# A change to a kernel

A Trainium2 kernel in raw Bass. Each change is traced through the code before it is run; then its result is given, and at the end why.

## The inputs

From the reference program:

~~~python
D_MODEL = 1024
BATCH = 1
SEQ = 256
DEPTH = 1
MIX_WIDTH = D_MODEL
MOBA_HEAD_DIM = 64
MOBA_WIDTH = MIX_WIDTH // 2
MOBA_HEADS = MOBA_WIDTH // MOBA_HEAD_DIM
MOBA_BLOCK = 256
MOBA_TOPK = 3
MOBA_Q_CHUNK = 64
GDN_HEAD_DIM = 128
GDN_WIDTH = MIX_WIDTH - MOBA_WIDTH
GDN_HEADS = GDN_WIDTH // GDN_HEAD_DIM
GDN_CONV = 4
GDN_CHUNK = 64
N_GROUPS = 4
EXPERTS_PER_GROUP = 8
EXPERT_TOPK = 2
EXPERT_FF = D_MODEL // 4
RMS_EPS = 1e-6
IN_SPLITS = (MOBA_WIDTH, MOBA_WIDTH, MOBA_WIDTH, 3 * GDN_WIDTH, GDN_WIDTH, GDN_HEADS, GDN_HEADS)
IN_PROJ_WIDTH = 3 * MOBA_WIDTH + 4 * GDN_WIDTH + 2 * GDN_HEADS
GRID_W = 64
CTX_LEN = 256
HEAD_DIM = 64
A_HEADS = 8
A_KV_HEADS = 2
A_WINDOW = 128
A_BLOCK = 128
B_HEADS = 8
NA_MAX_KH = 8
NA_KW = 16
NA_ROW_BLOCK = 2
A_WIDTH = A_HEADS * HEAD_DIM
A_KV_WIDTH = A_KV_HEADS * HEAD_DIM
B_WIDTH = B_HEADS * HEAD_DIM
MIX_WIDTH_2 = A_WIDTH + B_WIDTH
IN_COLS = A_WIDTH + 2 * A_KV_WIDTH + 3 * B_WIDTH
N_MOD = 6
ROPE_BASE = 10000.0
EPS = 1e-6
def setup_inputs(seed=0):
    out = dict(first_inputs(seed))
    for name, value in second_inputs(seed + 1).items():
        if name != "x":
            out[name + "_2"] = value
    return out
def setup_inputs(seed=0):
    import zlib
    import numpy as np
    out = dict(_drawn_inputs(seed))
    spreads = {}
    factors = {'gdn_norm': 3.549,
     'final_norm': 2.919,
     'b_mod_2': 3.455,
     'norm1_g_2': 6.725,
     'qn_a_2': 8.0,
     'kn_a_2': 8.0,
     'sink_a_2': 8.0,
     'qn_b_2': 8.0,
     'kn_b_2': 8.0,
     'rpb_b_2': 25.646,
     'on_a_2': 13.955,
     'on_b_2': 19.901,
     'norm2_g_2': 3.933}
    for name, (base, spread) in spreads.items():
        noise = np.random.default_rng([zlib.crc32(name.encode()), seed]).standard_normal(out[name].shape)
        drawn = base * np.exp(spread * noise) if base else spread * noise
        out[name] = __import__('jax').numpy.asarray(drawn.astype(out[name].dtype))
    for name, factor in factors.items():
        out[name] = (out[name] * factor).astype(out[name].dtype)
    return out
~~~

## The kernel

This version passes the check below. Parts that the changes do not touch are left out, as marked.

~~~python
from contextlib import ExitStack
import concourse.bass as bass
import numpy as np
from concourse import mybir
F32 = mybir.dt.float32
F32R = mybir.dt.float32r
I32 = mybir.dt.int32
ALU = mybir.AluOpType
ACT = mybir.ActivationFunctionType
AX = mybir.AxisListType.X
P = 128
T = 256
# ... lines 13 to 17 left out
HB = 64
BIG = 1e30
MH, MD = 8, 64
GH, GD = 4, 128
# ... lines 22 to 24 left out
NG, EG, NE, FF = 4, 8, 32, 256
NR = NG + NE
SLOTS = 32
EPG = P // SLOTS
ROUNDS = T // SLOTS
PASSES = NE // EPG
GRID = 64
AH, BH, HD = 8, 8, 64
# ... lines 33 to 46 left out
def constants():
    cols, at = [], {}
    def put(name, a):
        full = np.zeros((P, a.shape[1]), np.float32)
        full[:a.shape[0]] = a
        at[name] = (sum(c.shape[1] for c in cols), a.shape[1])
        cols.append(full)
    i = np.arange(P)
    put("ident", np.eye(P))
    put("neghalf", np.full((P, 16), -0.5))
    put("ident_blocks", np.tile(np.eye(HB), (2, 1)))
    put("upto", (i[:, None] <= i[None, :]).astype(np.float64))
    put("before", (i[:, None] < i[None, :]).astype(np.float64))
    put("ones", np.ones((P, P)))
    put("future", np.where(i[None, :] < i[:, None], BIG, 0.0))
    key = np.arange(T)
    put("causal", np.concatenate([np.where(i[None, :] > i[:, None], -BIG, 0.0),
                                  np.where(key[None, :] > P + i[:, None], -BIG, 0.0)], 1))
    half = np.arange(HB)
    for n in range(LEVELS - 1):
        b = 1 << n
        block = ((half[:, None] // (2 * b) == half[None, :] // (2 * b)) & (half[:, None] // b % 2 == 0)
                 & (half[None, :] // b % 2 == 1))
        put(f"level{n}", np.tile(block.astype(np.float64), (2, 1)))
    put("slots", np.tile(np.tile(np.arange(SLOTS), EPG)[None], (P, 1)))
    put("sum2", np.stack([(i % 32 == 0), (i % 32 == 1)], 1).astype(np.float64))
    put("sumrow", np.tile((i % 32 == 0)[:, None], (1, P)).astype(np.float64))
    q = np.arange(T)
# ... lines 75 to 81 stand in the diff
    ok = ok.reshape(T // GRID, GRID, T)[:, ::-1].reshape(T, T)
    flip = np.kron(np.eye(P // GRID), np.eye(GRID)[::-1])
    put("flip", flip)
    put("columns", np.where(ok, 0.0, -BIG).reshape(NB, P, T).transpose(1, 0, 2).reshape(P, NB * T))
    inv = (1.0 / (np.float32(10000.0) ** (np.arange(16, dtype=np.float32) / np.float32(16)))).astype(np.float32)
    ang = lambda pos: pos.astype(np.float32)[:, None] * inv[None]
    r, c = ang(q // GRID), ang(q % GRID)
    cos = np.concatenate([np.cos(r), np.cos(r), np.cos(c), np.cos(c)], 1)
    sin = np.concatenate([-np.sin(r), np.sin(r), -np.sin(c), np.sin(c)], 1)
    put("cos", cos.reshape(NB, P, HD).transpose(1, 0, 2).reshape(P, NB * HD))
    put("sin", sin.reshape(NB, P, HD).transpose(1, 0, 2).reshape(P, NB * HD))
    put("tie", np.tile(np.concatenate([np.arange(NG, 0, -1), np.arange(EG, 0, -1)])[None], (P, 1)))
    put("epsq", np.full((P, 1), GD * EPS))
    put("epsk", np.full((P, 1), EPS))
    return np.ascontiguousarray(np.concatenate(cols, 1).astype(np.float32)), at
ROWS = {}
# ... lines 98 to 103 left out
def two_blocks(nc, consts, where, i, out):
    with ExitStack() as ctx:
        def sb(name, shape, dt=F32):
            return ctx.enter_context(nc.sbuf_tensor(name, shape, dt))
        def sem(name):
            return ctx.enter_context(nc.semaphore(name))
        C = sb("consts", [P, consts.shape[1]])
        def c(name):
            a, n = where[name]
            return C[:, a:a + n]
# ... lines 114 to 118 left out
        for group in ((("hidden_parts", 2048, [P, 2, 2, 512]), ("unit_parts0", 8192, [P, 2, SLOT]),
# ... lines 120 to 127 left out
            with ExitStack() as place:
                for name, first, shape in group:
                    if first > end:
                        place.enter_context(nc.sbuf_tensor(f"before_{name}", [P, first - end], F32))
# ... lines 132 to 145 left out
        sink = sb("sinks", [P, AH])
        brow = sb("bmod_rows", [6 * KD, P])
        bcol = sb("bmod_cols", [P, 6 * KD])
        col = sb("small", [P, 512])
        csil = sb("silu_cols", [P, KD, 32])
        xjunk = sb("square_junk", [P, 2, 512])
        def ar(a, *dims):
            n = int(np.prod(dims))
            v = arena[:, a:a + n]
            if len(dims) == 1:
                return v
            names = "abcd"[:len(dims)]
            return v.rearrange(f"p ({' '.join(names)}) -> p {' '.join(names)}", **dict(zip(names[1:], dims[1:])))
# ... lines 159 to 191 left out
        first_places = {5: (ar(14848, 2, 512), ar(15872, 2, 512)), 6: (ar(20004, 2, 512), ar(21028, 2, 512)),
                        7: (ar(13312, 2, 512), ar(25636, 2, 512))}
        hTx = ar(0, KD, T)
        E2, PT2 = ar(24740, 4, 512), ar(22052, 4, 512)
        sqo, sqs = ar(4096, 2, 4, P), ar(5120, 4, P)
        oT, h3T = ar(2048, KD, T), ar(0, KD, T)
        hnx = ar(4096, NB, D)
# ... lines 199 to 206 stand in the diff
        fhid, fsg = ar(6144, 2, 512), ar(7168, 2, 512)
        tabs = ar(13824, 4, NB, HD)
        grows = ar(17444, NB, 512)
        PSV = [ctx.enter_context(nc.psum_tensor(f"psv{n}", [P, 512], F32)) for n in range(3)]
        PSA = [ctx.enter_context(nc.psum_tensor(f"psa{n}", [P, 512], F32)) for n in range(3)]
        PSX = [ctx.enter_context(nc.psum_tensor(f"psx{n}", [P, 512], F32)) for n in range(2)]
        rpb_pad = nc.dram_tensor("rpb_pad", (BH, 1024), F32, kind="Internal").ap()
        out_sum_ready, out_sum_added = sem("out_sum_ready"), sem("out_sum_added")
        tokens_gained = sem("tokens_gained")
        route_gained, logits_ready = map(sem, ("route_gained", "logits_ready"))
        halves_scaled, parts_squared = sem("halves_scaled"), sem("parts_squared")
        s_ident, s_const, s_gain, s_gate, s_rows, s_small, s_wr = map(sem, ("s_ident", "s_const", "s_gain", "s_gate", "s_rows", "s_small", "s_wr"))
        s_x = [sem(f"s_x{b}") for b in range(NB)]
        s_ctx, s_fin_bc, s_ffn_bc, s_out = map(sem, ("s_ctx", "s_fin_bc", "s_ffn_bc", "s_out"))
        s_pad0, s_pad1, s_pad2, s_bias_rows, bias_done = map(sem, ("s_pad0", "s_pad1", "s_pad2", "s_bias_rows", "bias_done"))
        v_ready, v_free, a_ready, a_free = map(sem, ("v_ready", "v_free", "a_ready", "a_free"))
        mod_ready, mod_copied = sem("mod_ready"), sem("mod_copied")
        power_req, power_done, dve_chain, act_chain = map(sem, ("power_req", "power_done", "dve_chain", "act_chain"))
        moe_unit_used, moe_onehots_picked = sem("moe_unit_used"), sem("moe_onehots_picked")
        ctx_landed, ctx_ready, ctx_copied = map(sem, ("ctx_landed", "ctx_ready", "ctx_copied"))
        ctx_a_landed, ctx_a_ready, ctx_a_copied = map(sem, ("ctx_a_landed", "ctx_a_ready", "ctx_a_copied"))
        unit_landed = [sem(f"unit_landed{n}") for n in range(NS)]
        expert_landed = [sem(f"expert_landed{n}") for n in range(MU)]
        first_landed = {n: sem(f"first_landed{n}") for n in first_places}
        squares_done, rows_normed, pad_done, silu_done, conv_done, qk_squares_done, qk_normed = map(
            sem, ("squares_done", "rows_normed", "pad_done", "silu_done", "conv_done", "qk_squares_done", "qk_normed"))
        log_decay_done, decay_rows_done, decay_exp_done, decay_arg_done, decay_done, csil_ready, csil_done, softplus_req, softplus_done = map(
            sem, ("log_decay_done", "decay_rows_done", "decay_exp_done", "decay_arg_done", "decay_done", "csil_ready", "csil_done", "softplus_req",
                  "softplus_done"))
        corner_zeroed, s_swapped = sem("corner_zeroed"), sem("s_swapped")
        level_masked, moba_values_done, moba_values_copied = map(sem, ("level_masked", "moba_values_done", "moba_values_copied"))
        moba_max_done, moba_exp_done, moba_probs_done, delta_out_done, first_block_done = map(
            sem, ("moba_max_done", "moba_exp_done", "moba_probs_done", "delta_out_done", "first_block_done"))
        route_exp_req, route_exp_done, chosen_done, trips_ready = map(
            sem, ("route_exp_req", "route_exp_done", "chosen_done", "trips_ready"))
        moe_onehots_done, moe_tokens_ready, moe_tokens_copied, moe_scatter_ready, moe_scatter_copied, moe_gate_up_done, moe_silu_done, moe_hidden_done, moe_hidden_turned, moe_hidden_copied, moe_down_done, moe_down_copied, moe_sums_ready, moe_sums_added = map(
            sem, ("moe_onehots_done", "moe_tokens_ready", "moe_tokens_copied", "moe_scatter_ready", "moe_scatter_copied", "moe_gate_up_done", "moe_silu_done", "moe_hidden_done", "moe_hidden_turned", "moe_hidden_copied", "moe_down_done",
                  "moe_down_copied", "moe_sums_ready", "moe_sums_added"))
        scores2_done, exps2_done, turned2_done, probs2_copied, heads_squared = map(sem, ("scores2_done", "exps2_done", "turned2_done", "probs2_copied", "heads_squared"))
        upper_done, lower_done, columns_split = map(sem, ("upper_done", "lower_done", "columns_split"))
        gates_projected, gates_copied = sem("gates_projected"), sem("gates_copied")
        in1_upper_done, in1_lower_done = sem("in1_upper_done"), sem("in1_lower_done")
        in2_upper_done, in2_lower_done, in2_unit_used, tokens_upper_done, tokens_split = map(
            sem, ("in2_upper_done", "in2_lower_done", "in2_unit_used", "tokens_upper_done", "tokens_split"))
# ... lines 251 to 258 stand in the diff
            sem, ("mlp_bank_ready", "mlp_down_done", "mlp_gate_done", "mlp_hidden_done", "mlp_sum_done", "result_done"))
        ss = col[:, 0:2]
        rstd = col[:, 4:6]
        both_ss, both_rstd = col[:, 0:4], col[:, 4:8]
        gab = col[:, 8:24].rearrange("p (b n) -> p b n", b=NB)
        beta = col[:, 24:32].rearrange("p (b n) -> p b n", b=NB)
        gl = col[:, 32:40].rearrange("p (b n) -> p b n", b=NB)
        Gc = col[:, 40:48].rearrange("p (b n) -> p b n", b=NB)
        gam = col[:, 48:56].rearrange("p (b n) -> p b n", b=NB)
        bgam = col[:, 56:60]
        nbeta = col[:, 60:68].rearrange("p (b n) -> p b n", b=NB)
        kd_arg, kd = col[:, 68:72], col[:, 72:76]
        gt = col[:, 76:100].rearrange("p (n b k) -> p n b k", n=3, b=NB)
        alog = col[:, 100:104]
        mmax = col[:, 104:108]
        msum = col[:, 108:112]
        minv = col[:, 112:116]
        ssg = col[:, 116:124]
        rsg = col[:, 132:140]
        nm2 = col[:, 144:176]
        rs2 = col[:, 176:208]
        den = col[:, 208:240]
# ... lines 281 to 286 stand in the diff
        gates_row = ar(25264, T)
        part_ss = col[:, 456:464]
        trips_i = sb("trips", [P, 2], I32)
        def slot_of(n):
            return ring[:, n % NS, :]
        pre = []
        def unit512(lst, w, c0, ncols=512):
            kk = SLOT // ncols
            for k0 in range(0, KD, kk):
                lst.append((ncols, w[k0 * P:(k0 + kk) * P, c0:c0 + ncols].rearrange("(k p) n -> p k n", p=P)))
# ... lines 297 to 301 left out
        pre.append((8, w_in[:, 3584:3592].rearrange("(k p) n -> p k n", p=P)))
# ... lines 303 to 323 left out
        mod_bank = PSX[1]
# ... lines 325 to 362 left out
        for n in range(FP):
            unit512(post, wg2, n * 256, 256)
            unit512(post, wu2, n * 256, 256)
            post.append((D, wd2[n * 256:(n + 1) * 256, :].rearrange("(k p) n -> p k n", p=P)))
# ... lines 367 to 371 left out
        NORM_AT = {"kca": (16, 2), "kcb": (0, 8), "ka": (20, 2), "qa": (24, 8), "kb": (40, 8), "qb": (0, 8)}
        NORMED = {"kca": 1, "kcb": 2, "ka": 3, "qa": 4, "kb": 5, "qb": 6}
        SQUARED = {"kca": 1, "kcb": 2, "ka": 3, "qa": 4, "kb": 6, "qb": 8}
        def norm_cols(name):
            first, nh = NORM_AT[name]
            return first, 2 * nh
# ... lines 378 to 382 left out
        def in2_view(v):
            return v.rearrange("p (k n) -> p k n", k=4)
        tiles2 = [(b, kind, h) for b in range(NB) for kind in range(2)
                  for h in (PAIRS_A if kind == 0 else range(8))]
        TB = (PSV[0], PSV[1])
        NT = len(tiles2)
# ... lines 389 to 394 stand in the diff
        def mlp_used(q):
            kind, n = mlp[q]
            return (mlp_down_done, n + 1) if kind == 2 else (mlp_bank_ready, 4 * n + 2 + 2 * kind)
        def mlp_behind(n):
            return [q for q in range(3 * n + 2 if n else 3, 3 * n + 5) if q < len(mlp)]
        block = ctx.enter_context(nc.Block())
        at = {}
        freed, freed2 = [], []
        @block.tensor
        def _(pe):
            def split_product(o, l, r, first, last):
                pe.matmul(o, l[0], r[0], start=first, stop=False)
# ... lines 407 to 421 left out
            def unit(k=1):
                nonlocal nu
                got = []
                for _ in range(k):
                    pe.wait_ge(unit_landed[nu % NS], 16 * (nu // NS + 1))
                    ncols, src = pre[nu]
                    got.append(slot_view(nu, ncols, src))
                    nu += 1
                return got
            ident = c("ident")
# ... lines 432 to 437 left out
            def turn(src):
# ... lines 439 to 457 left out
            pe.transpose(bank[:, 0:KD], rows[0:KD, :], ident[0:KD, 0:KD]).then_inc(v_ready, 1)
# ... lines 459 to 531 left out
            pe.transpose(bank[:, N_ROWS:N_ROWS + 6 * KD], brow[:],
                         ident[0:6 * KD, 0:6 * KD]).then_inc(v_ready, 1)
# ... lines 534 to 648 left out
            def moba_turn(h):
# ... lines 650 to 653 left out
                pe.transpose(bank[:, 2 * P:3 * P], mE[:, h % 2, 2 * P:3 * P], ident).then_inc(v_ready, 1)
# ... lines 655 to 917 left out
            def project_rows(n):
                nonlocal nu2
                banks = []
                for r in range(2):
# ... lines 922 to 939 left out
                    freed2.append(in2_used(u_))
            nt = 0
            def turn_heads(name, src_of, heads):
                nonlocal nt
                pe.wait_ge(qk2_normed, NORMED[name])
                for cp in range(0, len(heads), 2):
# ... lines 946 to 948 left out
                    for m, cc in enumerate(heads[cp:cp + 2]):
                        for b in range(NB):
                            mm = pe.transpose(PSV[nt % 3][:, m * T + b * P:m * T + b * P + P], src_of(b, cc), ident)
# ... lines 952 to 954 left out
            turn_heads("kca", lambda b, cc: cA[:, b, 0:128], [0])
            project_rows(3)
            turn_heads("ka", lambda b, cc: pA[:, b, 512:640], [0])
            turn_heads("kcb", lambda b, cc: cB[:, b, cc * P:(cc + 1) * P], [0, 1, 2, 3])
# ... lines 959 to 963 left out
            turn_heads("qa", lambda b, cc: pA[:, b, cc * P:(cc + 1) * P], [0, 1, 2, 3])
            queries_at = nt
            turn_heads("kb", lambda b, cc: pB[:, b, 512 + cc * P:512 + (cc + 1) * P], [0, 1, 2, 3])
            keys_at = nt
            SB = at["SB"] = (PSA[na % 3], PSA[(na + 2) % 3], PSA[(na + 1) % 3], PSV[2])
            def scores2(p):
                steps = []
                for n in (2 * p, 2 * p + 1):
                    if n >= 4:
                        pe.wait_ge(exps2_done, n - 3)
                    b, kind, h = tiles2[n]
                    if kind == 1 and h == 0:
# ... lines 976 to 1020 stand in the diff
                        vs += [cA[:, m, 128 + HD * (h // 4):128 + HD * (h // 4) + HD] for m in range(2)]
                    else:
                        vs = [pB[:, m, 1024 + h * HD:1024 + (h + 1) * HD] for m in range(2)]
                        vs += [cB[:, m, 512 + h * HD:512 + (h + 1) * HD] for m in range(2)]
                    steps.append([(PSX[n // 8 % 2][r0:r0 + HD, c0:c0 + P], vs[m], PT2[:, n % 4, m * P:(m + 1) * P])
                                  for m in range(4)])
                for m, two in enumerate(zip(*steps)):
                    for o_, l_, r_ in two:
                        mm = pe.matmul(o_, l_, r_, start=(m == 0), stop=(m == 3))
                        if m == 3:
                            mm.then_inc(values2_done, 1)
            out_units = [unit2(nu2 + m) for m in range(4)]
            nu2 += 4
            halves = {(0, 0): (SB[0], SB[1]), (0, 1): (PSV[(nv + 2) % 3], PSV[nv % 3]),
                      (1, 0): (PSV[(nv + 1) % 3], SB[2]), (1, 1): (PSX[0], PSX[1])}
            at["halves"] = halves
            def project_out(b, half, kinds=(0, 1)):
                for kind in kinds:
                    for k in range(4 * kind, 4 * kind + 4):
                        mm = pe.matmul(halves[b, half][kind][:], oT[:, k, b * P:(b + 1) * P],
# ... lines 1041 to 1045 left out
            turn_heads("qb", lambda b, cc: pB[:, b, cc * P:(cc + 1) * P], [0, 1, 2, 3])
            pe.wait_ge(mod_copied, MOD_LAST + 1)
            pe.matmul(PSX[1][:], c("sumrow"), t1, start=True, stop=True).then_inc(last_gate_summed, 1)
            pe.wait_ge(heads_copied, keys_at)
            for p in range(NT // 2 + 2):
                if 0 < p < NT // 2:
                    scores2(p)
                if p == 1:
                    pe.wait_ge(heads_copied, nt)
                if p >= 2:
                    if p == NT // 2 + 1:
                        project_out(0, 0, (1,))
                    values2(p - 2)
# ... lines 1059 to 1074 stand in the diff
            project_out(1, 0)
            freed2.extend([(halves_ready, 6)] * 2)
            pe.wait_ge(rows_normed, 6)
            turn_block(hnx, 0)
            h0_at = nv
            at["h", 0] = na
            pe.wait_ge(power_req, HEAD_POWERS[1])
# ... lines 1082 to 1088 left out
            acc = (PSX[0], PSX[1], fv[0], fa[0])
# ... lines 1090 to 1148 left out
        def _(sp):
# ... lines 1150 to 1158 left out
            for name, src in (("attn", v("attn_norm").rearrange("l (c p) -> (l c) p", p=P)),
# ... lines 1160 to 1169 left out
                r0 = ROWS[name]
                if src.shape[1] == HD:
                    sp.dma_start(rows[r0:r0 + 1, :].rearrange("a (t d) -> a t d", t=2),
                                 src.unsqueeze(1).broadcast_to((1, 2, HD))).then_inc(s_rows, 16)
                    continue
                sp.dma_start(rows[r0:r0 + src.shape[0], :], src).then_inc(s_gain if name == "attn" else s_rows, 16)
# ... lines 1176 to 1181 left out
            sp.dma_start(head4[:, 0, :], v("A_log").broadcast_to((P, 4))).then_inc(s_small, 16)
            sp.dma_start(head4[:, 1, :], v("dt_bias").broadcast_to((P, 4))).then_inc(s_small, 16)
            for n, name in enumerate(("qn_a_2", "kn_a_2", "qn_b_2", "kn_b_2")):
                sp.dma_start(qkn[:, n, :], v(name).broadcast_to((P, HD))).then_inc(s_small, 16)
            sp.dma_start(sink[:], v("sink_a_2").broadcast_to((P, AH))).then_inc(s_small, 16)
            for which in range(2):
                c0 = (2 + 3 * which) * D
                sp.dma_start(gbc[:, which, :], v("b_mod_2")[:, c0:c0 + D].broadcast_to((P, D))).then_inc(s_gate, 16)
# ... lines 1190 to 1279 left out
        def _(act):
            na = 0
            nch = 0
            def link(ins):
                nonlocal nch
                nch += 1
                ins.then_inc(act_chain, 1)
                act.wait_ge(act_chain, nch)
# ... lines 1288 to 1297 left out
            def turned(dst, scale=None, shift=None, pairs=(1, 3)):
                for kp in pairs:
                    bank = a_take()
                    for kk in range(2):
# ... lines 1302 to 1307 left out
                        else:
                            ins = act.activation(dst[:, k, :], b_, ACT.Identity, scale=scale[:, k:k + 1],
                                                 bias=shift[:, k:k + 1])
# ... lines 1311 to 1318 left out
            act.activation(row_parts[:, 0], hT, ACT.Copy).then_inc(in1_upper_done, 1)
            def upper1(j):
# ... lines 1321 to 1324 left out
                act.activation(in1_upper[IN1_UPPER[j]][:], slot_of(n), ACT.Copy).then_inc(in1_upper_done, 1)
            def conv_inputs(n):
                bank = a_take()
                act.activation(convin[:, 2 * n:2 * n + 2, 3:], bank[:].rearrange("p (c t) -> p c t", c=2),
                               ACT.Copy).then_inc(a_free, 1)
# ... lines 1330 to 1335 left out
            def moba_inputs(n):
                bank = a_take()
                act.activation(qk[:, 2 * n:2 * n + 2, :], bank[:].rearrange("p (c t) -> p c t", c=2),
                               ACT.Copy).then_inc(a_free, 1)
# ... lines 1340 to 1347 left out
            act.activation(gate_parts[:, 0].rearrange("p k c -> p (k c)"), slot_of(6)[:, 0:KD * 8],
                           ACT.Copy).then_inc(in1_upper_done, 1)
# ... lines 1350 to 1365 left out
            act.activation(gates_row[0:8, :], PSX[0][0:8, 0:T], ACT.Copy).then_inc(gates_copied, 1)
            act.wait_ge(s_const, 16)
            for n in range(4):
                bank = a_take()
                act.activation(sq[:, 2 * n:2 * n + 2, :], bank[:].rearrange("p (c t) -> p c t", c=2), ACT.Sqrt,
                               scale=(float(GD) if n < 2 else 1.0),
                               bias=(c("epsq") if n < 2 else c("epsk"))).then_inc(a_free, 1)
# ... lines 1373 to 1376 left out
            act.activation(alog[:], head4[:, 0, :], ACT.Exp).then_inc(softplus_done, 1)
# ... lines 1378 to 1386 left out
            def x_mod(n):
# ... lines 1388 to 1390 left out
                act.activation(mod_part(n), mod_bank[:], ACT.Copy).then_inc(mod_copied, 1)
            act.wait_ge(log_decay_done, 2)
            for j in range(2):
                act.dma_start(nbeta_swapped[HB * j:HB * j + HB], col[HB - HB * j:P - HB * j, 60:68]).then_inc(s_swapped, 16)
            act.activation(gam[:], Gc[:], ACT.Exp).then_inc(decay_exp_done, 1)
            act.wait_ge(decay_arg_done, 1)
            act.activation(kd[:], kd_arg[:], ACT.Exp).then_inc(decay_exp_done, 1)
            moba_inputs(3)
            act.activation(DU[:], DU[:], ACT.Exp).then_inc(decay_done, 1)
# ... lines 1400 to 1402 left out
            def level_xy(n):
# ... lines 1404 to 1407 left out
                if n == LEVELS - 1:
                    bank = a_take()
                    act.activation(Y[0:HB].rearrange("p b h j -> p (b h) j")[:, :, HB:P], blocks(bank, NB * GH)[0:HB],
                                   ACT.Copy).then_inc(a_free, 1)
                    return
                for odd in range(2 if n > 0 else 0):
                    bank = a_take()
                    act.activation(every_second(Xc, odd), blocks(bank, 4), ACT.Copy).then_inc(a_free, 1)
                if 0 < n < LEVELS - 2:
                    bank = a_take()
                    act.activation(Yc[:], blocks(bank, NB * GH), ACT.Copy).then_inc(a_free, 1)
                    return
                for odd in range(2):
                    bank = a_take()
                    if n == 0:
                        act.activation(every_second(Yc, odd), blocks(bank, 4), ACT.Copy).then_inc(a_free, 1)
# ... lines 1424 to 1429 left out
            def moba_exp(h):
# ... lines 1431 to 1433 left out
                for b in range(NB):
                    s0, n = b * P, (b + 1) * P
                    ins = act.activation(mE[:, h % 2, s0:s0 + n], mS[:, h % 2, s0:s0 + n], ACT.Exp,
                                         bias=mmax[:, 2 * (h % 2) + b:2 * (h % 2) + b + 1],
                                         accum_out=msum[:, 2 * (h % 2) + b:2 * (h % 2) + b + 1])
                ins.then_inc(moba_exp_done, 1)
            def x_moba(pair):
                act.wait_ge(moba_values_done, 2 * pair + 2)
                act.activation(mixT[:, pair, :], PSX[0][:, 0:T], ACT.Copy).then_inc(moba_values_copied, 1)
# ... lines 1443 to 1454 left out
            act.dma_start(ffn_bc, v("ffn_norm").broadcast_to((P, D))).then_inc(s_ffn_bc, 16)
# ... lines 1456 to 1464 left out
            act.dma_start(fin_bc, v("final_norm").unsqueeze(0).broadcast_to((P, D))).then_inc(s_fin_bc, 16)
# ... lines 1466 to 1474 left out
            def a_out(dsts):
                for dst in dsts:
                    bank = a_take()
                    act.activation(dst, bank[:, 0:dst.shape[1]], ACT.Copy).then_inc(a_free, 1)
            act.wait_ge(s_pad2, 16)
            act.wait_ge(route_exp_req, 1)
            act.activation(rt[:, 136:146], rt[:, 136:146], ACT.Exp).then_inc(route_exp_done, 1)
            mXT, mCT, mG, mHT, mY = PSA[0:2], PSV[0], PSV[1], PSV[2], (PSA[2], PSX[0])
            def context_out(b):
                act.wait_ge(ctx_a_ready, b + 1)
                act.activation(cA[:, b, :], mY[b][:, 0:256], ACT.Copy).then_inc(ctx_a_copied, 1)
            def expert_pass(t, first=False, context=None):
                if not first:
                    act.wait_ge(moe_gate_up_done, t)
                for half in range(2):
                    act.wait_ge(moe_tokens_ready, 2 * t + 1 + half)
                    act.activation(XT[:, 4 * half:4 * half + 4, :], mXT[half][:].rearrange("p (k s) -> p k s", k=4),
                                   ACT.Copy).then_inc(moe_tokens_copied, 1)
                def weights_out():
                    act.wait_ge(moe_scatter_ready, t + 1)
                    act.activation(CT[:], mCT[:, 0:NB * P], ACT.Copy).then_inc(moe_scatter_copied, 1)
# ... lines 1496 to 1505 left out
                def rows_out(half):
                    act.wait_ge(moe_down_done, 2 * t + 1 + half)
                    act.activation(Ysb[:, half, :], mY[half][:], ACT.Copy).then_inc(moe_down_copied, 1)
# ... lines 1509 to 1542 left out
            def upper2(n):
# ... lines 1544 to 1548 left out
                act.activation(in2_place(n)[:], slot_of(NPRE + n), ACT.Copy).then_inc(in2_upper_done, 1)
            def rows_out(n, dsts, squared=None):
                for b, dst in enumerate(dsts):
                    bank = a_take()
                    src = bank[:, 0:dst.shape[1]] if len(dst.shape) == 2 else bank[:].rearrange("p (v c d) -> p v c d", c=4, v=2)
                    act.activation(dst, src, ACT.Copy).then_inc(a_free, 1)
# ... lines 1555 to 1560 left out
            def heads_out(dst, scale=None):
                nonlocal nt
                chunks = dst.shape[1]
                for cp in range(0, chunks, 2):
# ... lines 1565 to 1570 left out
                    else:
                        ins = act.activation(dst[:, cp:cp + w_, :], bank, ACT.Copy, scale=scale)
# ... lines 1573 to 1577 left out
            for b in range(NB):
# ... lines 1579 to 1581 left out
                act.activation(token_parts[:, 0, b], hTx[:, :, b * P:(b + 1) * P], ACT.Copy).then_inc(tokens_upper_done, 1)
# ... lines 1583 to 1589 left out
            for b in range(NB):
                bank = a_take()
                act.activation(pA[:, b, 512:768], bank[:, 0:256], ACT.Copy).then_inc(a_free, 1)
# ... lines 1593 to 1601 left out
            heads_out(kcaT, gain_col("kna"))
            upper2(8)
            rows_out(3, [pB[:, b, 0:512] for b in range(NB)], ("qb", [pB[:, b, 0:512] for b in range(NB)]))
            heads_out(kaT)
            heads_out(kcbT, gain_col("knb"))
            act.wait_ge(qk2_normed, NORMED["qa"])
            x_mod(MOD_LAST)
            act.wait_ge(first_block_done, NB)
# ... lines 1610 to 1647 stand in the diff
                act.wait_ge(unit_landed[(NPRE + u_) % NS], 16 * ((NPRE + u_) // NS + 1))
                if q >= 3:
                    act.wait_ge(*mlp_used(q - 3))
                act.activation(unit_parts[q % 3][:, 0, :], slot_of(NPRE + u_), ACT.Copy).then_inc(upper_done, 1)
            act.wait_ge(values2_done, NT)
            for q in range(3):
                upper(q)
# ... lines 1655 to 1669 left out
        def _(dve):
            nv = nch = nrs = nsq = 0
            vec = nc.vector
            def link(ins):
                nonlocal nch
                nch += 1
                ins.then_inc(dve_chain, 1)
                dve.wait_ge(dve_chain, nch)
# ... lines 1678 to 1682 left out
            def rsqrt(src, dst, n, scale=None):
# ... lines 1684 to 1838 left out
            def level_w(n):
                outs = [v_take()[:, 0:4 * HB].rearrange("p (k j) -> p k j", k=4) for _ in range(2)]
                scale = nbeta.rearrange("p b n -> p (b n)")
# ... lines 1842 to 2017 left out
            vec.tensor_tensor(sel[:], g4, s8.unsqueeze(2).broadcast_to((P, NB, NG, EG)), ALU.mult).then_inc(chosen_done, 1)
# ... lines 2019 to 2041 left out
            dve.sem_inc(v_free, 2)
# ... lines 2043 to 2133 left out
            def head_sums(name, srcs):
                nonlocal nrs
                first, nh = NORM_AT[name]
                for b, src in enumerate(srcs):
                    dve.wait_ge(rows2_squared, SQUARED[name] + b)
                    n = 2 * nh // len(srcs)
                    vec.tensor_reduce(ssn[:, first + b * n:first + (b + 1) * n], src, AX, ALU.add).then_inc(rows2_summed, 1)
                dve.wait_ge(rows2_summed, SQUARED[name] + len(srcs) - 1)
                a_, n = norm_cols(name)
                vec.tensor_scalar(rsn[:, a_:a_ + n], ssn[:, a_:a_ + n], 1.0 / HD, EPS, ALU.mult, ALU.add).then_inc(power_req, 1)
# ... lines 2144 to 2147 left out
            def head_scale(name, views, gain=None):
                first, nh = NORM_AT[name]
# ... lines 2150 to 2166 left out
                ins.then_inc(qk2_normed, 1)
# ... lines 2168 to 2181 left out
            head_sums("ka", [sq_rows.rearrange("p b (h d) -> p b h d", d=HD)[:, :, 0:2, :]])
# ... lines 2183 to 2186 left out
            for n in range(2):
                gain, by = qkn[:, n, :], (0.125, 1.0)[n]
                vec.scalar_tensor_tensor(tabs[:, 2 * n], c("cos").rearrange("p (b d) -> p b d", b=NB), by,
                                         gain.unsqueeze(1).broadcast_to((P, NB, HD)), ALU.mult, ALU.mult)
                for w_ in range(2):
                    def part(v_, w__):
                        return v_.rearrange("p (u w s) -> p u w s", u=2, w=2)[:, :, w__, :]
                    for b in range(NB):
                        ins = vec.scalar_tensor_tensor(part(tabs[:, 2 * n + 1, b, :], w_),
                                                       part(c("sin")[:, b * HD:(b + 1) * HD], w_), by,
# ... lines 2197 to 2205 left out
            dve.wait_ge(qk2_normed, NORMED["ka"])
# ... lines 2207 to 2210 left out
            head_sums("qb", [by_heads(sq_rows[:, b, :], 8) for b in range(NB)])
            def mask_bias(b):
                mask = c("columns")[:, b * T:(b + 1) * T].unsqueeze(1).broadcast_to((P, BH, T))
                dve.wait_ge(s_bias_rows, 64 * (b + 1))
                vec.tensor_tensor(bias[b], bias[b], mask, ALU.add).then_inc(bias_done, 1)
            head_scale("qb", [pB[:, b, 0:512] for b in range(NB)])
            def last_gate():
# ... lines 2218 to 2241 stand in the diff
                nrs += 1
                assert nrs == HEAD_POWERS[b]
                vec.tensor_scalar(rs5[:, 2 * b:2 * b + 2], PSX[0][:, 4 * b:4 * b + 4].rearrange("p (k c) -> p k c", c=2)[:, :, 0],
                                  1.0 / 512, EPS, ALU.mult, ALU.add).then_inc(power_req, 1)
            def lower(q):
                dve.wait_ge(upper_done, q + 1)
# ... lines 2248 to 2276 stand in the diff
                xv = xres[:, b, half * 512:half * 512 + 512]
                gate = gbc[:, 0, half * 512:half * 512 + 512]
                for kind in range(2):
                    m = 4 * b + 2 * half + kind
                    dve.wait_ge(halves_ready, m + 1)
                    if m % 4 == 0:
# ... lines 2283 to 2350 left out
        def _(pool):
# ... lines 2352 to 2383 left out
            for name in ("kca", "kcb", "ka", "qa", "kb", "qb"):
                first, n = norm_cols(name)
# ... lines 2386 to 2408 left out
~~~

## The check

Each version is built for the chip and then run in the instruction-level simulator with its race detector on. The run must end, and the outputs must be finite and agree with the reference within bounds. A version can fail by a data race, a semaphore race, a deadlock, NaN or inf, wrong values, a read of memory that it has not written, or a refusal by the build. The simulator fills memory that was never written with NaN and refuses most reads of bytes that still belong to an earlier tile. The race detector takes semaphore waits and drains, with what follows from them, as order. Queue order serves between TensorE's matmuls and transposes, except in the row-tile case below; on another engine it does not order a compute instruction's write after an earlier compute instruction's read, whatever the distance. It also counts as data races, when nothing orders them, two engines on one PSUM bank and 32-partition quadrant, reads included; two matmuls from different row tiles of one tiling mode into one bank and quadrant; and two Pool instructions in which different Q7 cores both read or both write the same 16 partitions, the cores being counted from each operand's start partition. A wait on an engine's compute instruction covers its earlier compute instructions. Most reads of SBUF or PSUM bytes last written under another tensor's name are refused, padding included.

## Change 1, to the kernel above

~~~diff
--- before.py
+++ after.py
@@ -75,7 +75,6 @@
     near = np.where(np.abs(key[None] - q[:, None]) <= 128, 0.0, -BIG)
     edge = np.concatenate([near[0:P, P:T], near[P:T, 0:P]], 1)
     put("window", edge)
-    put("window_swapped", np.roll(edge, GRID, 0))
     qc, kc = q % GRID, key % GRID
     cs = np.clip(qc - 8, 0, GRID - 16)
     ok = (kc[None] >= cs[:, None]) & (kc[None] < cs[:, None] + 16)
@@ -199,8 +198,9 @@
         xgain = ar(24736, NB, D)
         pA = ar(8192, NB, 768)
         pB = ar(9728, NB, 1536)
-        qaT, kaT, qbT, kbT = ar(15360, 4, T), ar(16384, 1, T), ar(16640, 4, T), ar(17664, 4, T)
-        kcaT, kcbT = ar(18688, 1, T), ar(18944, 4, T)
+        keys_a, qaT, keys_b, qbT = ar(15360, 1, 2 * T), ar(15872, 4, T), ar(16896, 4, 2 * T), ar(18944, 4, T)
+        kaT, kcaT, kbT, kcbT = keys_a[:, :, 0:T], keys_a[:, :, T:2 * T], keys_b[:, :, 0:T], keys_b[:, :, T:2 * T]
+        o_scaled, share_cols, share_rows = ar(5632, 512), ar(12800, AH, HD), ar(13312, 512)
         bias = (ar(6144, BH, T), ar(0, BH, T))
         sq_kca, sq_kcb, sq_rows = ar(16384, NB, 128), ar(15360, NB, 512), ar(14336, NB, 512)
         t0, t1 = ar(12800, 512), ar(13312, 512)
@@ -251,8 +251,10 @@
         last_gate_summed, last_gate_added = sem("last_gate_summed"), sem("last_gate_added")
         rows2_squared, rows2_summed, heads_turned, heads_copied = map(
             sem, ("rows2_squared", "rows2_summed", "heads_turned", "heads_copied"))
-        qk2_normed, max2_done, sink_exp_done, probs2_normed, values2_done, values2_copied = map(
-            sem, ("qk2_normed", "max2_done", "sink_exp_done", "probs2_normed", "values2_done", "values2_copied"))
+        qk2_normed, max2_done, sink_exp_done, values2_done, values2_copied = map(
+            sem, ("qk2_normed", "max2_done", "sink_exp_done", "values2_done", "values2_copied"))
+        sinks_shifted, shares_ready, heads_scaled, heads_summed = map(
+            sem, ("sinks_shifted", "shares_ready", "heads_scaled", "heads_summed"))
         sums2_ready, halves_ready, halves_added = map(sem, ("sums2_ready", "halves_ready", "halves_added"))
         mlp_gate_summed, mlp_up_summed = sem("mlp_gate_summed"), sem("mlp_up_summed")
         mlp_bank_ready, mlp_down_done, mlp_gate_done, mlp_hidden_done, mlp_sum_done, result_done = map(
@@ -281,6 +283,8 @@
         ssn = col[:, 240:304]
         rsn = col[:, 368:432]
         mxt = col[:, 432:434]
+        nsink = col[:, 474:482]
+        warm = col[:, 482:483]
         ss5, rs5 = col[:, 440:444], col[:, 448:452]
         nbeta_swapped = col[:, 464:472]
         qnb_col = col[:, 472:473]
@@ -389,6 +393,13 @@
         def stat(n):
             b, kind, h = tiles2[n]
             return kind * 16 + b * 8 + h
+        def stats_of(k):
+            first = stat(8 * k) - tiles2[8 * k][2]
+            return slice(first, first + 8)
+        def turn_at(n):
+            return n + max(0, n - 2) // 8
+        def shares_at(k):
+            return min(8 * k + 10, NT) + k
         mlp = [(0, 0), (1, 0)]
         for n in range(FP):
             mlp += [(m, n + 1) for m in range(2) if n + 1 < FP] + [(2, n)]
@@ -976,45 +987,46 @@
                         pe.wait_ge(bias_done, b + 1)
                     bank = SB[n % 4]
                     if kind == 0:
-                        r0, ch, kch, qT, kT, kcT = HD * (h // 4), h % 4, 0, qaT, kaT, kcaT
-                        plain, masked = (0, P) if b == 0 else (P, 0)
+                        r0 = HD * (h // 4)
+                        st = [(bank[:], qaT[r0:r0 + HD, h % 4, b * P:(b + 1) * P], keys_a[r0:r0 + HD, 0, :], True, True)]
                     else:
-                        r0, ch, kch, qT, kT, kcT = HD * (h % 2), h // 2, h // 2, qbT, kbT, kcbT
-                    q = qT[r0:r0 + HD, ch, b * P:(b + 1) * P]
-                    keys, ckeys = kT[r0:r0 + HD, kch, :], kcT[r0:r0 + HD, kch, :]
-                    if kind == 0:
-                        st = [(bank[:, plain:plain + P], q, keys[:, plain:plain + P], True, True),
-                              (bank[:, masked:masked + P], q, keys[:, masked:masked + P], True, False)]
-                        mask, turn, k0, kn = (c("window_swapped") if n % 2 else c("window"))[:, b * P:(b + 1) * P], ident, masked, P
-                    else:
-                        st = [(bank[:, 0:T], q, keys, True, False)]
-                        mask, turn, k0, kn = bias[b][:, h, :], c("flip"), 0, T
-                    for m in range(2):
-                        i0, o0 = GRID * (m ^ n % 2), GRID * m
-                        st.append((bank[o0:o0 + GRID, k0:k0 + kn], turn[i0:i0 + GRID, i0:i0 + GRID], mask[i0:i0 + GRID],
-                                   False, True))
-                    steps.append(st + [(bank[:, T:2 * T], q, ckeys, True, True)])
+                        r0 = HD * (h % 2)
+                        st = [(bank[:], qbT[r0:r0 + HD, h // 2, b * P:(b + 1) * P], keys_b[r0:r0 + HD, h // 2, :], True, False)]
+                        for m in range(2):
+                            i0, o0 = GRID * (m ^ n % 2), GRID * m
+                            st.append((bank[o0:o0 + GRID, 0:T], c("flip")[i0:i0 + GRID, i0:i0 + GRID],
+                                       bias[b][i0:i0 + GRID, h, :], False, True))
+                    steps.append(st)
                 for two in zip(*steps):
                     for o_, l_, r_, first, last in two:
                         mm = pe.matmul(o_, l_, r_, start=first, stop=last)
                         if two[0] is steps[0][-1]:
                             mm.then_inc(scores2_done, 1)
             def turn2(n):
-                pe.wait_ge(probs2_normed, n + 1)
-                if n >= 2:
-                    pe.wait_ge(probs2_copied, n - 1)
+                pe.wait_ge(exps2_done, n + 1)
+                t = turn_at(n)
+                if t >= 2:
+                    pe.wait_ge(probs2_copied, t - 1)
                 for m in range(4):
-                    mm = pe.transpose(TB[n % 2][:, m * P:(m + 1) * P], E2[:, n % 4, m * P:(m + 1) * P], ident)
+                    mm = pe.transpose(TB[t % 2][:, m * P:(m + 1) * P], E2[:, n % 4, m * P:(m + 1) * P], ident)
+                mm.then_inc(turned2_done, 1)
+            def shares_by_query(k):
+                pe.wait_ge(shares_ready, k + 1)
+                t = shares_at(k)
+                pe.wait_ge(probs2_copied, t - 1)
+                for cc in range(4):
+                    mm = pe.matmul(TB[t % 2][:, cc * P:(cc + 1) * P], share_cols[:, 2 * cc:2 * cc + 2, :], ident,
+                                   start=True, stop=True)
                 mm.then_inc(turned2_done, 1)
             def values2(p):
                 steps = []
                 for n in (2 * p, 2 * p + 1):
-                    pe.wait_ge(probs2_copied, n + 1)
+                    pe.wait_ge(probs2_copied, turn_at(n) + 1)
                     b, kind, h = tiles2[n]
                     if n == 8:
                         pe.wait_ge(last_gate_added, 1)
                     if n % 8 == 0 and n >= 16:
-                        pe.wait_ge(values2_copied, n // 8 - 1)
+                        pe.wait_ge(heads_scaled, n // 8 - 1)
                     r0, c0 = HD * (h % 2), P * (h // 2)
                     if kind == 0:
                         vs = [pA[:, m, 640 + HD * (h // 4):640 + HD * (h // 4) + HD] for m in range(2)]
@@ -1059,16 +1071,19 @@
                 if 1 <= p <= NT // 2:
                     turn2(2 * p - 2)
                     turn2(2 * p - 1)
+                if p % 4 == 1 and p > 4:
+                    shares_by_query(p // 4 - 1)
                 if p == NT // 2 - 1:
                     pe.wait_ge(values2_copied, 2)
                     pe.wait_ge(exps2_done, NT - 2)
                     project_out(0, 0, (0,))
             def square_sums(k):
-                pe.wait_ge(values2_copied, k + 1)
+                pe.wait_ge(heads_summed, k + 1)
                 pe.matmul(PSX[0][:, 2 * k:2 * k + 2], sqs[:, k, :], c("ones")[:, 0:2],
                           start=True, stop=True).then_inc(sums2_ready, 1)
             for k in range(3):
                 square_sums(k)
+            pe.wait_ge(probs2_copied, shares_at(3) + 1)
             project_out(0, 1)
             pe.wait_ge(power_req, HEAD_POWERS[0])
             square_sums(3)
@@ -1610,38 +1625,47 @@
             rows_out(4, [pB[:, b, 1024:1536] for b in range(NB)])
             heads_out(qaT)
             heads_out(kbT, gain_col("knb"))
+            act.activation(warm, sink[:, 0:1], ACT.Exp, scale=0.0)
             heads_out(qbT, qnb_col)
             def head_squares(k):
-                act.wait_ge(values2_done, 8 * (k + 1))
+                act.wait_ge(heads_scaled, k + 1)
                 if k >= 2:
-                    act.wait_ge(values2_copied, k - 1)
-                act.activation(sqo[:, k % 2, :, :], PSX[k % 2][:].rearrange("p (c t) -> p c t", c=4),
+                    act.wait_ge(heads_summed, k - 1)
+                act.activation(sqo[:, k % 2, :, :], o_scaled.rearrange("p (c t) -> p c t", c=4),
                                ACT.Square).then_inc(heads_squared, 1)
             def exps2(n):
                 SB = at["SB"]
                 act.wait_ge(max2_done, n + 1)
-                b, kind, h = tiles2[n]
-                if kind == 0:
-                    act.activation(den[:, stat(n):stat(n) + 1], sink[:, h:h + 1], ACT.Exp,
-                                   bias=nm2[:, stat(n):stat(n) + 1]).then_inc(sink_exp_done, 1)
                 if n >= 4:
-                    act.wait_ge(turned2_done, n - 3)
+                    act.wait_ge(turned2_done, turn_at(n - 4) + 1)
                 act.activation(E2[:, n % 4, :], SB[n % 4][:], ACT.Exp, bias=nm2[:, stat(n):stat(n) + 1],
                                accum_out=rs2[:, stat(n):stat(n) + 1]).then_inc(exps2_done, 1)
-            def probs2(m):
-                act.wait_ge(turned2_done, m + 1)
-                if m >= 4:
-                    act.wait_ge(values2_done, m - 3)
-                act.activation(PT2[:, m % 4, :], TB[m % 2][:], ACT.Copy).then_inc(probs2_copied, 1)
-            for p in range(NT // 2 + 3):
+            def sink_exps(k):
+                act.wait_ge(sinks_shifted, k // 2 + 1)
+                act.activation(den[:, stats_of(k)], den[:, stats_of(k)], ACT.Exp).then_inc(sink_exp_done, 1)
+            def probs2(n):
+                act.wait_ge(turned2_done, turn_at(n) + 1)
+                if n >= 4:
+                    act.wait_ge(values2_done, n - 3)
+                act.activation(PT2[:, n % 4, :], TB[turn_at(n) % 2][:], ACT.Copy).then_inc(probs2_copied, 1)
+            def shares_out(k):
+                act.wait_ge(turned2_done, shares_at(k) + 1)
+                if k >= 1:
+                    act.wait_ge(heads_scaled, k)
+                act.activation(share_rows, TB[shares_at(k) % 2][:], ACT.Copy).then_inc(probs2_copied, 1)
+            for p in range(NT // 2 + 4):
                 if p < NT // 2:
                     exps2(2 * p)
                     exps2(2 * p + 1)
-                if p % 4 == 2 and p > 4:
+                if p % 8 == 3 and p < NT // 2:
+                    sink_exps(p // 4)
+                if p % 4 == 3 and p > 4:
                     head_squares(p // 4 - 1)
                 if 1 <= p <= NT // 2:
                     probs2(2 * p - 2)
                     probs2(2 * p - 1)
+                if p % 4 == 1 and p > 4:
+                    shares_out(p // 4 - 1)
             def upper(q):
                 kind, n = mlp[q]
                 u_ = at["mlp"] + 3 * n + kind
@@ -2218,24 +2242,34 @@
                 dve.wait_ge(last_gate_summed, 1)
                 gv = gbc[:, 1, 512:1024]
                 vec.tensor_tensor(gv, gv, PSX[1][:], ALU.add).then_inc(last_gate_added, 1)
-            def norm_probs(n):
-                b, kind, h = tiles2[n]
-                j = stat(n)
-                dve.wait_ge(exps2_done, n + 1)
-                total = rs2[:, j:j + 1]
-                if kind == 0:
-                    link(vec.tensor_tensor(total, total, den[:, j:j + 1], ALU.add))
+            def shift_sinks(k):
+                dve.wait_ge(max2_done, 8 * k + 8)
+                vec.tensor_tensor(den[:, stats_of(k)], sink[:], nm2[:, stats_of(k)], ALU.add).then_inc(sinks_shifted, 1)
+            def shares(k):
+                dve.wait_ge(exps2_done, 8 * k + 8)
+                total = rs2[:, stats_of(k)]
+                if k % 2 == 0:
+                    dve.wait_ge(sink_exp_done, k // 2 + 1)
+                    link(vec.tensor_tensor(total, total, den[:, stats_of(k)], ALU.add))
                 link(vec.reciprocal(total, total))
-                vec.tensor_scalar(E2[:, n % 4, :], E2[:, n % 4, :], total, None, ALU.mult).then_inc(probs2_normed, 1)
+                if k >= 1:
+                    dve.wait_ge(turned2_done, shares_at(k - 1) + 1)
+                vec.tensor_copy(share_cols, total.unsqueeze(2).broadcast_to((P, AH, HD))).then_inc(shares_ready, 1)
             def outputs(k):
                 b, kind = divmod(k, 2)
-                dve.wait_ge(heads_squared, k + 1)
-                vec.tensor_reduce(sqs[:, k, :], sqo[:, k % 2, :, :].rearrange("p c t -> p t c"), AX, ALU.add)
+                dve.wait_ge(values2_done, 8 * k + 8)
+                dve.wait_ge(probs2_copied, shares_at(k) + 1)
+                vec.tensor_tensor(o_scaled, PSX[k % 2][:], share_rows, ALU.mult).then_inc(heads_scaled, 1)
+                dve.wait_ge(heads_scaled, k + 1)
                 for cc in range(4):
                     row = ROWS["on_a"] + 4 * kind + cc
-                    ins = vec.tensor_scalar(oT[:, 4 * kind + cc, b * P:(b + 1) * P], PSX[k % 2][:, cc * P:(cc + 1) * P],
+                    ins = vec.tensor_scalar(oT[:, 4 * kind + cc, b * P:(b + 1) * P], o_scaled[:, cc * P:(cc + 1) * P],
                                             vc[:, row:row + 1], None, ALU.mult)
                 ins.then_inc(values2_copied, 1)
+            def head_sums2(k):
+                dve.wait_ge(heads_squared, k + 1)
+                vec.tensor_reduce(sqs[:, k, :], sqo[:, k % 2, :, :].rearrange("p c t -> p t c"), AX,
+                                  ALU.add).then_inc(heads_summed, 1)
             def head_norm(b):
                 nonlocal nrs
                 dve.wait_ge(sums2_ready, 3 + b)
@@ -2248,29 +2282,39 @@
                 kind, n = mlp[q]
                 hi, lo = (unit_parts[q % 3][:, m, :] for m in range(2))
                 vec.tensor_tensor(lo, slot_of(NPRE + at["mlp"] + 3 * n + kind), hi, ALU.subtract).then_inc(lower_done, 1)
-            def max2(n):
-                b, kind, h = tiles2[n]
-                j = stat(n)
-                dve.wait_ge(scores2_done, n + 1)
-                src = at["SB"][n % 4][:]
+            def max2(p):
+                for n in (2 * p, 2 * p + 1):
+                    b, kind, h = tiles2[n]
+                    dve.wait_ge(scores2_done, n + 1)
+                    bank = at["SB"][n % 4]
+                    if kind == 0:
+                        far = bank[:, (1 - b) * P:(2 - b) * P]
+                        link(vec.tensor_tensor(far, far, c("window")[:, b * P:(b + 1) * P], ALU.add))
+                        ins = vec.tensor_reduce(mxt[:, n % 2:n % 2 + 1], bank[:], AX, ALU.max, negate=True)
+                    else:
+                        j = stat(n)
+                        vec.tensor_reduce(nm2[:, j:j + 1], bank[:], AX, ALU.max, negate=True).then_inc(max2_done, 1)
                 if kind == 0:
-                    link(vec.tensor_reduce(mxt[:, n % 2:n % 2 + 1], src, AX, ALU.max))
-                    vec.tensor_scalar(nm2[:, j:j + 1], mxt[:, n % 2:n % 2 + 1], sink[:, h:h + 1], -1.0,
-                                      ALU.max, ALU.mult).then_inc(max2_done, 1)
-                else:
-                    vec.tensor_reduce(nm2[:, j:j + 1], src, AX, ALU.max, negate=True).then_inc(max2_done, 1)
-            for p in range(NT // 2 + 3):
+                    link(ins)
+                    j, h0 = stat(2 * p), tiles2[2 * p][2]
+                    vec.tensor_tensor(nm2[:, j:j + h - h0 + 1:h - h0], mxt, nsink[:, h0:h + 1:h - h0],
+                                      ALU.min).then_inc(max2_done, 2)
+            vec.tensor_scalar(nsink, sink[:], -1.0, None, ALU.mult)
+            for p in range(NT // 2 + 4):
                 if p < NT // 2:
-                    max2(2 * p)
-                    max2(2 * p + 1)
+                    max2(p)
+                    if p % 8 == 3:
+                        shift_sinks(p // 4)
                     if p in (1, 8):
                         mask_bias(p // 8)
                     if p == 2:
                         last_gate()
-                    norm_probs(2 * p)
-                    norm_probs(2 * p + 1)
+                if p % 4 == 0 and p > 0 and p <= NT // 2:
+                    shares(p // 4 - 1)
                 if p % 4 == 2 and p > 4:
                     outputs(p // 4 - 1)
+                if p % 4 == 3 and p > 4:
+                    head_sums2(p // 4 - 1)
             head_norm(0)
             lower(0)
             def add_attention(b, half):
~~~

### Trace

1. Hunks in order.
 - The constant `window_swapped` goes.
 - The q/k area becomes `keys_a` 15360-15872, `qaT` 15872-16896, `keys_b` 16896-18944, `qbT` 18944-19968. `o_scaled` is 5632-6144, `share_cols` 12800-13312 (t0's bytes), `share_rows` 13312-13824 (t1's bytes).
 - `probs2_normed` goes; `sinks_shifted`, `shares_ready`, `heads_scaled`, `heads_summed` come.
 - `nsink` is col 474-482 and `warm` 482. `stats_of`, `turn_at`, `shares_at` are added.
 - PE: scores take one 512-column matmul, the window mask leaves PE, and turns count by `turn_at`. `shares_by_query` is new, values wait on `heads_scaled`, square sums wait on `heads_summed`, and `project_out(0, 1)` gets a wait.
 - ACT: a warm Exp, `head_squares` from `o_scaled`, `sink_exps`, `shares_out`, 20 trips.
 - DVE: `shift_sinks`, `shares`, `outputs`, `head_sums2`, pairwise `max2`.

2. Counters. `turn_at(n)` gives 0..9 for n=0..9, 11 for n=10, 18 for 17, 20 for 18, 27 for 25, 29 for 26, 34 for 31. `shares_at` gives 10, 19, 28, 35: exactly the holes. PE issues shares at p=5, 9, 13, 17, after turns 9, 17, 25, 31. ACT runs `shares_out` at the same p, after the same probs. Both sequences number 0..35, and the parity of TB agrees. A turn t reuses TB after `probs2_copied >= t-1`, which covers copy t-2.

3. Scores, kind 0. `keys_a[r0:r0+HD, 0, :]` is 512 columns, plain keys then context keys, in one full bank. The two tiles of a pair go to different banks, so the row tiles do not meet. The pair's h values need h0 < h, for the slices in `max2`.

4. Scores, kind 1. The 512-column matmul clears the bank's bits and sets them. The flip matmuls have start=False into 0:T, so they add. Could row tiles collide? For even n the first matmul is in row tile 0 with 128 output columns; flips are 64x64 tiles, m=0 rows 0 to partitions 0-63, m=1 rows 64 to partitions 64-127. The flips hit disjoint quadrants, and the big matmul is of another tiling mode. Columns T:2T never get a stop flag of their own; the Trainium skill says `last_mm` has no observable effect on hardware.

5. Mask on DVE. `far = bank[:, (1 - b) * P:(2 - b) * P]` is 128:256 for b=0 and 0:128 for b=1, matching `edge`. One PSUM and one SBUF input, fp32 output: legal. `link` orders the add before the reduce. `nm2 = min(-max, -sink)` equals the old value. The slice `j:j+h-h0+1:h-h0` has two elements.

6. `mxt` reuse: the next pair's first reduce follows a `link(add)` issued after the reader, so that self-wait covers the read. `nsink` is written before the first `link` and read after it. `max2_done` rises by 2 on one instruction. The Trainium skill's overview lists compute increments as 1, while the code already uses `sem_inc(v_free, 2)`; this stays a small build doubt. `exps2(n)` needs n+1, reached when both banks are finished.

7. Sinks. `shift_sinks` runs at p=3 (waits 8) and p=11 (waits 24); max2 has then given 8 and 24. `den` becomes sink+nm2; ACT exps it in place after `sinks_shifted` 1 and 2; `shares(0)` and `shares(2)` wait `sink_exp_done` 1 and 2.

8. Shares. DVE at p=4, 8, 12, 16 waits `exps2_done` 8, 16, 24, 32. Each in-place step on `total` is linked. From k=1, overwriting `share_cols` waits for the PE reader by `turned2_done`. The matmul gives out[m, q] = total[q, 2cc + m//64], which is the values layout (partition 64·(h%2), column block h//2).

9. Deadlock by hand. PE p=5: `shares_ready` 1 comes from DVE p=4, which needs exps 0..7 and the ACT p=3 sink exp. Its wait `probs2_copied >= 9` needs ACT p=5 `probs2(8)`, preceded by exps 10, 11, which need max2(5) on DVE and scores2(5), already issued. PE p=6 turn t=12 waits 11, given by `shares_out(0)`. Middle: `values2(8)` at PE p=10 waits `heads_scaled` 1, given by DVE p=6; n=24 at p=14 waits 2, given at DVE p=10. Last: DVE p=18 waits `probs2_copied` 36 from ACT p=17; ACT p=19 squares, DVE p=19 sums. No cycle.

10. `o_scaled`, one buffer. DVE rewrites it at p=10, 14, 18. ACT's read is closed by `head_sums2(k)` waiting `heads_squared`. DVE's own four oT reads need a later self-wait: links in max2 at p=8, in max2 at p=11, and in `shares(3)` at p=16 provide it. The reader after the write waits `heads_scaled`.

11. `share_rows`: rewriting waits `heads_scaled` k. Its bytes were t1, read by PE's sumrow matmul, which precedes turn 10 on PE, so `turned2_done` 11 covers it. After the loop, ACT's `upper` writes may alias the area, but `head_squares(3)` on ACT first waits `heads_scaled` 4, the last reader.

12. `square_sums(0)` waits only `heads_summed` 1 and writes PSX[0]. Might `outputs(2)` still read that bank? PE has waited `shares_ready` 4, given at DVE p=16, after `outputs(2)` at p=14. `square_sums(3)` waits `heads_summed` 4, which also covers oT and PSX[1] for the later projections. `project_out(0, 1)` waits all 36 copies, so TB is free; SB[0] and SB[1] at p=15 are covered by `exps2_done` 30.

13. Other removed waits. In the loop PSX is no longer read by ACT, and DVE's oT instructions now read `o_scaled`, so replacing `values2_copied` by `heads_scaled` for values is enough. `sqo` reuse waits `heads_summed`. PT2 reuse still waits `values2_done` n-3. E2 reuse waits the turn of n-4.

14. `warm` reads `sink` before any `max2_done`. ACT has waited `qk2_normed` 4, after DVE used `qkn` from the same `s_small` group; the exact wait is not printed.

15. New addresses. `kcaT` (15616-15872) now lies inside `sq_kcb` (15360-16384). ACT writes it once kca is turned, hence after `qk2_normed` 1. It is safe if `head_sums("kcb")` precedes `head_scale("kca")` on DVE; those lines are left out. `kcbT` is now written earlier at 17152-18944, touching `grows` bytes and perhaps others; their readers are left out too. `kaT` at 15360 follows normed 3, past kcb. Last use of t0 before `share_cols` is also unprinted.

16. Weighing. All printed counts, bank handovers and same-engine reuses close. The riskiest new access is `kcaT` over `sq_kcb`, with kcbT's earlier write beside it. No printed line closes or breaks it; the nearest is `pe.wait_ge(qk2_normed, NORMED[name])`. The forecast is a pass, with a data race in that area the likeliest failure.

Verdict before the run: it passes the check (chance of passing: 73 in 100).

### Result

The version passed the check. It also gave the right result on a Trainium2 chip.

## Why change 1 passed

A near version failed with a data race:

~~~text
RaceCondition: Single-core race (core 0)
READ(small) without proper synchronization with prior op WRITE(small) which is DVE instruction #540, but this READ is only synchronized with DVE instructions through #539.
Prior Instruction I-6563 : DVE TensorTensor out=[dt.float32@small_set+147:[[512, 128], [3, 2]]] in=[dt.float32@small_set+432:[[512, 128], [1, 2]], dt.float32@small_set+477:[[512, 128], [3, 2]]] op=AluOpType.min  update:S[max2_done]+=2
Current Instruction I-6564 : DVE TensorTensor out=[dt.float32@small_set+208:[[512, 128], [1, 8]]] in=[dt.float32@sinks_set:[[8, 128], [1, 8]], dt.float32@small_set+144:[[512, 128], [1, 8]]] op=AluOpType.add  update:S[sinks_shifted]++1
~~~

From that version to this one:

~~~diff
--- before.py
+++ after.py
@@ -2244,4 +2244,5 @@
                 vec.tensor_tensor(gv, gv, PSX[1][:], ALU.add).then_inc(last_gate_added, 1)
             def shift_sinks(k):
+                dve.wait_ge(max2_done, 8 * k + 8)
                 vec.tensor_tensor(den[:, stats_of(k)], sink[:], nm2[:, stats_of(k)], ALU.add).then_inc(sinks_shifted, 1)
             def shares(k):
@@ -2259,6 +2260,6 @@
                 dve.wait_ge(values2_done, 8 * k + 8)
                 dve.wait_ge(probs2_copied, shares_at(k) + 1)
-                link(vec.tensor_tensor(o_scaled, PSX[k % 2][:], share_rows, ALU.mult))
-                dve.sem_inc(heads_scaled, 1)
+                vec.tensor_tensor(o_scaled, PSX[k % 2][:], share_rows, ALU.mult).then_inc(heads_scaled, 1)
+                dve.wait_ge(heads_scaled, k + 1)
                 for cc in range(4):
                     row = ROWS["on_a"] + 4 * kind + cc
~~~

The most easily broken place is `shift_sinks`. It reads `nm2[:, stats_of(k)]` directly after `max2(p)` issues the `ALU.min` that writes the last pair of columns of that group to be filled. Both instructions run on DVE.

The `link(ins)` in `max2` stands before the `min`, so its self-wait reaches only the last reduce. `dve.wait_ge(max2_done, 8 * k + 8)` covers the `min`. At p=3 it asks for 8, after four pairs of 2. At p=11 it asks for 24, after eight kind 0, eight kind 1 and eight kind 0 increments.

The near version lacked that line. The diff's other hunk only moves the `heads_scaled` increment onto the multiply and waits for it there; the message does not concern it. The message names the pair: the write I-6563 starts at column 147 with step 3 (nm2 columns 3 and 6). The read I-6564 takes eight columns from 144. The read is synchronized only through #539, while the write is #540. Instruction #539 is, by the code, the reduce that `link(ins)` waited for.

The deciding rule comes from the message and the check: DVE queue order does not order a read after a write. The Trainium skill's VectorE page says that the drain does not make a same-engine read-after-write safe, and that a semaphore does. The near version on the chip: not run.

The trace in hindsight. The forecast was right. 

Step 7 touched the deciding line, "`shift_sinks` runs at p=3 (waits 8) and p=11 (waits 24)". It checked only that the counts are reached. It never asked whether the preceding `link` would have covered the `min`, which it would not.

Step 16 called `kcaT` over `sq_kcb` the riskiest access. Steps 14 and 15 rested on left-out lines, and step 11 only supposed an alias. The pass found no race there.

The result also settles step 6's doubt: `.then_inc(max2_done, 2)` was built, passed and gave the right result on the chip.

To carry over. When per-item DVE work is merged into a group that reads a row of fresh statistics, check that a wait or an explicit drain covers the last writer itself. A `link` on the instruction before that writer does not cover it.
